# A change to a kernel

A Trainium2 kernel in raw Bass. Each change is traced through the code before it is run; then its result is given, and at the end why.

## The inputs

From the reference program:

~~~python
D_MODEL = 1024
BATCH = 1
SEQ = 1024
DEPTH = 1
CTX_LEN = 256
GRID_W = 64
N_MOD = 6
EPS = 1e-6
GLA_HEADS = 4
GLA_DK = 64
GLA_DV = 128
GLA_LR = 16
GLA_TAU = 16.0
GLA_CHUNK = 64
ML_HEADS = 4
ML_DH = 128
ML_CHUNK = 64
CONV_K = 3
N_GROUPS = 4
EXP_PER_GROUP = 8
N_EXPERTS = N_GROUPS * EXP_PER_GROUP
TOP_K = 2
D_EXPERT = 512
MOE_BLOCK = 128
GLA_QK_W = GLA_HEADS * GLA_DK
GLA_V_W = GLA_HEADS * GLA_DV
ML_W = ML_HEADS * ML_DH
MIX_W = GLA_V_W + ML_W
IN_SPLITS = (GLA_QK_W, GLA_QK_W, GLA_V_W, GLA_V_W, 2 * GLA_LR, 2 * ML_W, ML_W, ML_W, 2 * ML_HEADS, 2 * ML_HEADS)
IN_W = sum(IN_SPLITS)
MIX_WIDTH = 512
N_BRANCH = 4
MLA_HEADS = 8
QK_NOPE = 64
QK_ROPE = 32
V_HEAD = 64
Q_LORA = 384
KV_LORA = 256
ROPE_THETA = 10000.0
Q_BLOCK = 128
POOL_WINDOWS = (2, 4, 8, 16)
POOL_GROUP = MIX_WIDTH // 4
SSD_HEADS = 8
SSD_HEADDIM = 64
SSD_GROUPS = 2
SSD_STATE = 64
SSD_CHUNK = 128
CONV_WIDTH = 4
SSD_XBC = SSD_HEADS * SSD_HEADDIM + 2 * SSD_GROUPS * SSD_STATE
LRU_BLOCKS = 8
def setup_inputs(seed=0):
    out = dict(first_inputs(seed))
    for name, value in second_inputs(seed + 1).items():
        if name != "x":
            out[name + "_2"] = value
    return out
def setup_inputs(seed=0):
    import zlib
    import numpy as np
    out = dict(_drawn_inputs(seed))
    spreads = {}
    factors = {'ml_conv_b': 8.0,
     'ml_i_b': 8.0,
     'ml_norm_g': 3.014,
     'router_group_b': 3.49,
     'router_expert_b': 4.253,
     'q_norm_2': 8.0,
     'kv_norm_2': 8.0,
     'ssd_conv_b_2': 48.168,
     'ssd_d_2': 39.336,
     'lru_conv_b_2': 12.986,
     'lru_b_a_2': 200.0,
     'lru_b_i_2': 64.0,
     'g_ple_2': 200.0,
     'pool_scale_2': 5.961,
     'ssd_dt_bias_2': 64.0,
     'ssd_a_log_2': 8.0,
     'ssd_norm_2': 8.0,
     'lru_w_a_2': 2.925,
     'g_mlp_2': 3.628}
    for name, (base, spread) in spreads.items():
        noise = np.random.default_rng([zlib.crc32(name.encode()), seed]).standard_normal(out[name].shape)
        drawn = base * np.exp(spread * noise) if base else spread * noise
        out[name] = __import__('jax').numpy.asarray(drawn.astype(out[name].dtype))
    for name, factor in factors.items():
        out[name] = (out[name] * factor).astype(out[name].dtype)
    return out
~~~

## The kernel

This version passes the check below. Parts that the changes do not touch are left out, as marked.

~~~python
import math
from contextlib import ExitStack
import numpy as np
import concourse.bass as bass
from concourse import mybir
F32 = mybir.dt.float32
I32 = mybir.dt.int32
F32R = mybir.dt.float32r
U32 = mybir.dt.uint32
ALU = mybir.AluOpType
ACT = mybir.ActivationFunctionType
AX = mybir.AxisListType
P = 128
D = 1024
KD = D // P
SEQ, CTX = 1024, 256
# ... lines 17 to 19 left out
NCC, NCX = CTX // CH, SEQ // CH
NCH = NCC + NCX
GRID_W = 64
NEG = -1e30
BANK = 512
NE, NG, EG, DE = 32, 4, 8, 512
SLOT = 128
NBLK = SEQ * 2 // SLOT + NE
class Stage:
    def __init__(self, nc, name):
        self.nc, self.name, self.stack, self.used = nc, name, ExitStack(), []
# ... lines 31 to 39 left out
    def ps(self, name, shape=(P, BANK)):
        return self.stack.enter_context(self.nc.psum_tensor(f"{self.name}_{name}", list(shape), F32))
    def sem(self, name):
        self.used.append(self.nc.alloc_semaphore(f"{self.name}_{name}"))
        return self.used[-1]
    def sems(self, name, n):
        return [self.sem(f"{name}{i}") for i in range(n)]
class Steps:
    def __init__(self, eng, sem, n=0):
        self.eng, self.sem, self.n = eng, sem, n
    def then(self, ins):
        ins.then_inc(self.sem, 1)
        self.n = self.n + 1
        self.eng.wait_ge(self.sem, self.n)
def chunks_of(total, step=BANK):
    return [(a, min(step, total - a)) for a in range(0, total, step)]
def load(nc, name, pairs):
    with Stage(nc, name) as s:
        loaded = s.sem("loaded")
        with nc.Block() as block:
            @block.sync
            def _(sp):
                for dst, src in pairs:
                    sp.dma_start(dst, src).then_inc(loaded, 16)
                sp.wait_ge(loaded, 16 * len(pairs))
def product3(nc, out, w, x, first, last):
    nc.tensor.matmul(out, w[0], x[0], start=first, stop=False)
    nc.tensor.matmul(out, w[0], x[1], start=False, stop=False)
    return nc.tensor.matmul(out, w[1], x[0], start=False, stop=last)
# ... lines 69 to 74 left out
        self.low = [s.sb(f"low{j}", [P, size], F32R) for j in range(2)]
        self.w_in, self.rounded, self.split, self.used = s.sems("w_in", 2), s.sem("rounded"), s.sems("split", 2), s.sems("used", 2)
    def load(self, sp):
        with sp.Fori(0, self.turns // 2) as i:
            for j in range(2):
                sp.wait_ge(self.split[j], i)
                sp.dma_start(self.raw[j][:], self.w[i * 2 + j]).then_inc(self.w_in[j], 16)
# ... lines 82 to 92 left out
    def tile(self, j, k):
        return self.high[j][:, k * P:(k + 1) * P], self.low[j][:, k * P:(k + 1) * P]
GLA_H, GLA_DK, GLA_DV, LR = 4, 64, 128, 16
ML_H, ML_D = 4, 128
# ... lines 97 to 104 left out
        self.nc, self.A, self.C, self.h, self.mod = nc, A, C, (hh, hl), C["mod"]
        self.cs, self.bias = s.sb("cs", [P, KD, 2]), s.sb("bias", [P, 6 * KD])
# ... lines 107 to 111 left out
        self.pm, self.ps, self.slab = banks[0], banks[1:4], banks[4:8]
        self.x_in, self.w_in, self.low = s.sems("h_x_in", 3), s.sems("h_w_in", self.RING), s.sems("h_low", 2)
# ... lines 114 to 116 left out
        self.moved, self.turned = s.sem("h_moved"), s.sem("h_turned")
# ... lines 118 to 132 left out
        S = self.nc.scalar
# ... lines 134 to 172 left out
        V, st = self.nc.vector, Steps(dve, self.own)
# ... lines 174 to 221 left out
    def ready(self, pe, i):
        for x in range(2):
            pe.wait_ge(self.low[x], KD // 2 * (i + 1))
# ... lines 225 to 229 left out
        self.nc, self.A, self.R, self.h, self.banks = nc, A, R, (hh, hl), banks
# ... lines 231 to 233 left out
        self.raw, self.high, self.low = ([s.sb(f"{n}{j}", [P, D], dt) for j in range(2)] for n, dt in (("raw", F32), ("high", F32R), ("low", F32R)))
        self.one, self.ob = s.sb("one", [P, 1]), [s.sb(f"ob{j}", [P, BANK]) for j in range(3)]
        self.filled, self.begun, self.taken, self.rounded, self.turned, self.placed = (
            s.sem("z_" + n) for n in ("filled", "begun", "taken", "rounded", "turned", "placed"))
        self.w_in, self.split, self.used, self.stored = s.sems("w_in", 2), s.sems("split", 2), s.sems("used", 2), s.sems("z_stored", 3)
# ... lines 239 to 249 left out
    def load(self, sp, n):
        if n >= N_Z + 2:
            sp.wait_ge(self.modulated, 2 * (n - N_Z - 1))
        elif n >= 2:
            sp.wait_ge(self.split[n % 2], n // 2)
        sp.dma_start(self.raw[n % 2][:], self.A["w_in_s"][n] if n < N_Z else self.rest(n - N_Z)).then_inc(self.w_in[n % 2], 16)
# ... lines 256 to 317 left out
    def take(self, act, count, to=None):
        S = self.nc.scalar
# ... lines 320 to 362 left out
        self.nc, self.A, self.R, self.w, self.b = nc, A, R, w, b
# ... lines 364 to 366 left out
        self.consts, self.zeroed, self.summed, self.own, self.gated, self.stored = (
            s.sem("c_" + n) for n in ("consts", "zeroed", "summed", "own", "gated", "stored"))
        self.steps = 0
    def load(self, sp):
        for dst, src in ((self.w, "conv_w"), (self.b, "conv_b")):
            sp.dma_start(dst[:], self.A[src]).then_inc(self.consts, 16)
# ... lines 373 to 381 left out
        r0, r1 = (lo - CTX) // GRID_W, (a + m - CTX) // GRID_W
# ... lines 383 to 385 left out
        V, j, rows = self.nc.vector, n % 2, self.ROWS
        st = Steps(dve, self.own, self.steps)
# ... lines 388 to 408 left out
    def constants(s):
        return (s.sb("fac", [P, NCH, 2, 2, 3]), s.sb("up", [P, 2, P]), s.sb("upb", [P, 4]), s.sb("f", [P, 3, NCH]),
                s.sb("cv_w", [P, GridConv.TILES, 9]), s.sb("cv_b", [P, GridConv.TILES]))
    def __init__(self, nc, s, q, A, R, Z, pa, pk, pst, C, constants):
        self.nc, self.A, self.R, self.Z, self.pa, self.pk, self.pst, self.C = nc, A, R, Z, pa, pk, pst, C
# ... lines 414 to 436 left out
    def load(self, sp):
        for dst, src in ((self.up[:], self.A["gla_up_w"]), (self.upb[:], self.A["gla_up_b"])):
            sp.dma_start(dst, src).then_inc(self.got, 16)
        self.conv.load(sp)
# ... lines 441 to 445 left out
        V, st = self.nc.vector, Steps(dve, self.own)
# ... lines 447 to 486 left out
        S, u = self.nc.scalar, self.u
# ... lines 488 to 492 left out
        S, g, u, f = self.nc.scalar, self.g, self.u, self.f
# ... lines 494 to 547 left out
        V = self.nc.vector
        st = Steps(dve, self.own, self.done + 3 * n)
# ... lines 550 to 562 left out
        for half in range(2):
# ... lines 564 to 591 left out
class Memory:
    W = ML_D + 1
    def __init__(self, nc, s, q, A, R, Z, banks, C, earlier):
        self.nc, self.A, self.R, self.Z, self.C, self.earlier = nc, A, R, Z, C, earlier
        self.X, self.Q, self.EQ, self.EX = banks[0:4:2], banks[1:4:2], banks[4], banks[5]
        self.banks = [banks[0], banks[1], banks[4]]
# ... lines 598 to 609 left out
        (self.zeroed, self.got, self.exped, self.rows, self.turned, self.own, self.read, self.in_, self.start, self.o_done, self.den_read, self.stepped, self.updated) = (
            s.sem("m_" + n) for n in ("zeroed", "got", "exped", "rows", "turned", "own", "read", "in", "start", "o_done", "den_read", "stepped", "updated"))
        self.decayed, self.fourth, self.given = s.sem("m_decayed"), s.sem("m_fourth"), s.sem("m_given")
        self.rows_up, self.args, self.exps, self.qk_done, self.kt_done, self.q_in, self.weighed, self.kw_done, self.gave, self.arg_own, self.stored = (
            s.sems("m_" + n, 2) for n in ("rows_up", "args", "exps", "qk_done", "kt_done", "q_in", "weighed", "kw_done", "gave", "arg_own", "stored"))
# ... lines 615 to 625 left out
        V, st = self.nc.vector, Steps(dve, self.own)
        ig, fg, t, unit = self.ig, self.fg, self.t, self.unit
# ... lines 628 to 659 left out
        S = self.nc.scalar
# ... lines 661 to 666 left out
        S = self.nc.scalar
# ... lines 668 to 730 left out
        S, Z = self.nc.scalar, self.Z
# ... lines 732 to 748 left out
    def vector(self, dve):
        V, H, W = self.nc.vector, ML_H, self.W
# ... lines 751 to 754 left out
        scale = ML_D ** -0.5
# ... lines 756 to 759 left out
        st = Steps(dve, self.own, self.steps)
# ... lines 761 to 774 left out
                    st.then(V.tensor_tensor(self.arg[d][:], self.arg[d][:], self.C["cut"][:, d].unsqueeze(1).broadcast_to([P, H, CH]), ALU.min))
# ... lines 776 to 821 left out
def first_scans(nc, A, R, mod, C):
    with Stage(nc, "zs") as s:
# ... lines 824 to 827 left out
        constants = Linear.constants(s)
# ... lines 829 to 834 left out
        turned = [pst[:, 0], pst[:, 1]]
# ... lines 836 to 955 left out
class Bridge:
    H, NO, NW, NB, NT, NU = 8, 3, 3, 2, 3, 2 * KD
    def __init__(self, nc, A, R, C):
        self.nc, self.A, self.R, self.C, self.mod = nc, A, R, C, C["mod"]
# ... lines 960 to 969 left out
        self.raw_in, self.x_in = m.sems("raw_in", 3), m.sems("x_in", 2)
# ... lines 971 to 980 left out
        self.x1 = [s.sb(f"x1{j}", [P, BANK]) for j in range(self.NT)]
# ... lines 982 to 993 left out
        self.banks, self.lb, self.sm = [s.ps(f"b{j}") for j in range(self.NB)], s.ps("lb"), s.ps("sm")
# ... lines 995 to 1005 left out
    def half(self, c):
        return slice(c * BANK, (c + 1) * BANK)
    def sums_up_to(self, u):
        return (KD - 1) * (u // KD) + u % KD
    def load(self, sp):
        A, R = self.A, self.R
# ... lines 1012 to 1026 left out
        def residual(u):
            if u >= self.NT:
                sp.wait_ge(self.x1_out[u % self.NT], 16 * (u // self.NT))
                sp.wait_ge(self.x1_sq, u - self.NT + 1)
            sp.dma_start(self.x1[u % self.NT][:], A["xT"][:, u % KD, self.half(u // KD)]).then_inc(self.x1_in[u % self.NT], 16)
# ... lines 1032 to 1075 left out
    def gpsimd(self, pool):
        G = self.nc.gpsimd
        def gains(c):
# ... lines 1079 to 1081 left out
        def low(u):
            pool.wait_ge(self.w_high, u + 1)
            if u >= self.NW:
                pool.wait_ge(self.used, u - self.NW + 1)
            G.tensor_tensor(self.wl[u % self.NW][:], self.wraw[u % 2][:], self.wh[u % self.NW][:].bitcast(F32), ALU.subtract).then_inc(self.split, 1)
# ... lines 1087 to 1111 left out
    def tensor(self, pe):
        T, C, mod = self.nc.tensor, self.C, self.mod
        E = NG + NE
        def turn(c):
            pe.wait_ge(self.normed, c + 1)
            if c >= 2:
                pe.wait_ge(self.gated, c - 1)
            for n in range(KD):
                mm = T.transpose(self.pt[c % 2][:, n // 4, n % 4 * CH:(n % 4 + 1) * CH], self.y[c % 2][:, n * CH:(n + 1) * CH], C["ident"][:])
            mm.then_inc(self.turned, 1)
        def unit(u):
# ... lines 1123 to 1129 left out
            cut, j = self.half(u // KD), u % self.NW
# ... lines 1131 to 1134 left out
        def spread():
            pe.wait_ge(self.left, NCX)
            for k in range(KD):
                mm = T.matmul(self.pt[0][:, k // 4, k % 4 * P:(k % 4 + 1) * P], mod[:, 3 * KD + k, 0:1].broadcast_to([P, P]), C["ident"][:], start=True, stop=True)
            mm.then_inc(self.spread, 1)
# ... lines 1140 to 1223 left out
    def scalar(self, act):
        S = self.nc.scalar
        def square(c):
            act.wait_ge(self.added, c + 1)
            S.activation(self.out[c % self.NO][:, 1], self.out[c % self.NO][:, 0], ACT.Square).then_inc(self.squared, 1)
# ... lines 1229 to 1239 left out
        def round_(c):
            act.wait_ge(self.gated, c + 1)
            S.activation(self.mixh[:, :, c * CH:(c + 1) * CH], self.t[c % 2][:], ACT.Copy).then_inc(self.rounded, 1)
# ... lines 1243 to 1251 left out
        def squared(u):
# ... lines 1253 to 1351 left out
    def vector(self, dve):
        V, mod, H = self.nc.vector, self.mod, self.H
        st = Steps(dve, self.own)
# ... lines 1355 to 1363 left out
        def bias():
            dve.wait_ge(self.biased, 1)
            V.tensor_tensor(self.rb[:], self.banks[1][:, 0:NG + NE], self.rb[:], ALU.add).then_inc(self.bias_read, 1)
        def add(c):
            o = self.out[c % self.NO]
            dve.wait_ge(self.o_in[c], 32)
            V.tensor_tensor(o[:, 0], o[:, 0], o[:, 1], ALU.add).then_inc(self.added, 1)
# ... lines 1371 to 1389 left out
        def low(c):
            at = slice(c * CH, (c + 1) * CH)
            dve.wait_ge(self.rounded, c + 1)
            V.tensor_tensor(self.mixl[:, :, at], self.t[c % 2][:], self.mixh[:, :, at].bitcast(F32), ALU.subtract).then_inc(self.left, 1)
        def x1(u):
# ... lines 1395 to 1404 left out
        def mean(c):
            r = self.rc[:, 4 * c:4 * c + 4]
            dve.wait_ge(self.summed, c + 1)
            V.tensor_scalar(r, self.sm[:, 0:4], 1.0 / D, EPS, ALU.mult, ALU.add).then_inc(self.x_meant, 1)
            dve.wait_ge(self.x_rooted, c + 1)
            V.reciprocal(r, r).then_inc(self.x_inverted, 1)
# ... lines 1411 to 1457 left out
        def weigh(c):
            s, wt = slice(4 * c, 4 * c + 4), self.C["wt"]
            dve.wait_ge(self.soft, c + 1)
            st.then(V.tensor_reduce(self.gs[:, s], self.e5[:, s, 0:NG], AX.X, ALU.add))
            st.then(V.tensor_scalar(self.t8[:, s], self.e5[:, s, NG], 1.0, None, ALU.add))
            st.then(V.tensor_tensor(self.gs[:, s], self.gs[:, s], self.t8[:, s], ALU.mult))
            st.then(V.reciprocal(wt[:, s, 0], self.gs[:, s]))
            st.then(V.tensor_tensor(wt[:, s, 1], wt[:, s, 0], self.e5[:, s, NG], ALU.mult))
# ... lines 1466 to 1594 left out
def experts(nc, A, R, C, B):
    U = 4 * D
    with Stage(nc, "ex") as s:
        owner, pairs, raw_in, x_in = B.owner, B.pairs, B.raw_in, B.x_in
# ... lines 1599 to 1604 left out
        px, py, pg, pu, pt = s.ps("px", [P, 2 * BANK]), s.ps("py", [P, 2 * BANK]), s.ps("pg"), s.ps("pu"), s.ps("pt")
        carry = s.sb("carry", [P, 1])
        idx_in, scattered, stored = s.sem("idx_in"), s.sem("scattered"), s.sems("stored", 2)
        (carried, rounded, left, used, turned, xh_done, xl_done, silu, hid_done, h_turned, hh_done, hl_done, taken) = (s.sem(n) for n in (
            "carried", "rounded", "left", "used", "turned", "xh_done", "xl_done", "silu", "hid_done", "h_turned", "hh_done", "hl_done", "taken"))
        turn = lambda t: t.rearrange("p (k t) -> p k t", t=P)
        half = lambda t, x: t[:, x * 2 * D:(x + 1) * 2 * D]
        with nc.Block() as block:
# ... lines 1613 to 1615 left out
            def _(sp):
                def unit(m, slot, e, part):
                    if not isinstance(m, int) or m >= 3:
                        sp.wait_ge(left, m * 2 - 4)
                    sp.dma_start(raw[slot][:], A["expert_w"][e * 3 + part]).then_inc(raw_in[slot], 16)
# ... lines 1621 to 1657 left out
            def _(pe):
# ... lines 1659 to 1663 left out
                def up(u, out, start, j, halves=(0, 1)):
                    for x_ in halves:
                        pe.wait_ge(left, start + x_ + 1)
                        for k in range(4 * x_, 4 * x_ + 4):
                            cut = slice(k * DE, (k + 1) * DE)
# ... lines 1669 to 1679 left out
                with pe.Fori(0, n) as i:
                    for j in range(2):
# ... lines 1682 to 1692 left out
                        for x_ in range(2):
                            pe.wait_ge(left, b * 6 + (7 + x_))
                            for k in range(2 * x_, 2 * x_ + 2):
                                for g in range(2):
                                    cut = slice(k * D + g * BANK, k * D + (g + 1) * BANK)
# ... lines 1698 to 1750 left out
            def _(dve):
                V = nc.vector
                def low(u, slot, order, x_):
                    dve.wait_ge(rounded, order + 1)
                    V.tensor_tensor(half(wl[u], x_), half(raw[slot], x_), half(wh[u], x_).bitcast(F32), ALU.subtract).then_inc(left, 1)
# ... lines 1756 to 1764 left out
                with dve.Fori(0, n) as i:
                    for j in range(2):
# ... lines 1767 to 1774 left out
                        V.tensor_tensor(hl[:], turn(pt[:]), hh[:].bitcast(F32), ALU.subtract).then_inc(hl_done, 1)
# ... lines 1776 to 1779 left out
def first_block(nc, A, R, C):
    with Stage(nc, "b1") as s:
        mod = C["mod"]
        C["blanked"], C["cleared"] = s.sem("blanked"), s.sem("cleared")
        first_scans(nc, A, R, mod, C)
        with Stage(nc, "moe") as m:
            B = Bridge(nc, A, R, C)
# ... lines 1787 to 1790 left out
            with Stage(nc, "br") as s:
                B.room(s)
                with nc.Block() as block:
                    @block.sync
                    def _(sp):
                        B.load(sp)
# ... lines 1797 to 1809 left out
MH, NOPE, ROPE, VH = 8, 64, 32, 64
# ... lines 1811 to 1822 left out
class Join:
    NR = 3
    def __init__(self, nc, s, q, A, R, C, high, rest, gains, banks):
        self.nc, self.A, self.R, self.C, self.h, self.gains = nc, A, R, C, (high, rest), gains
        self.dest, self.wt, self.mod = C["dest"], C["wt"], C["mod"]
        self.x = q.sb("x", [P, KD, SEQ])
        self.r = [[q.sb(f"r{j}{k}", [P, D]) for k in range(2)] for j in range(self.NR)]
        self.y, self.sq = ([q.sb(f"{n}{j}", [P, D]) for j in range(2)] for n in ("y", "sq"))
        self.hy = [q.sb(f"hy{j}", [P, BANK]) for j in range(4)]
# ... lines 1832 to 1851 stand in the diff
            sp.dma_start(self.R["xa"][k], self.x[:, k, :]).then_inc(self.stored, 16)
        self.over(sp)
    def over(self, eng):
        eng.wait_ge(self.stored, 16 * KD)
    def gather(self, pool, t):
        if t >= self.NR:
            pool.wait_ge(self.mixed, t - self.NR + 1)
        for k in range(2):
            self.nc.gpsimd.indirect_dma_start(out=self.r[t % self.NR][k][:], out_offset=None, in_=self.R["yrows"],
                                              in_offset=bass.IndirectOffsetOnAxis(ap=self.dest[:, t, k:k + 1], axis=0)).then_inc(self.got[t % self.NR], 16)
    def cut(self, c):
# ... lines 1863 to 1894 stand in the diff
                V.scalar_tensor_tensor(xs, self.pt[t % 2][k // 4][:, k % 4 * P:(k % 4 + 1) * P], self.mod[:, 5 * KD + k, 0:1], xs, ALU.mult, ALU.add).then_inc(self.added, 1)
        def mean(c):
            v, v2, ts = self.v[:, 4 * c:4 * c + 4], self.v2[:, 4 * c:4 * c + 4], self.ps[:, 8 * c:8 * c + 8].rearrange("p (t s) -> p t s", s=2)
            dve.wait_ge(self.summed, 4 * c + 4)
            V.tensor_scalar(v2, ts, 1.0 / D, None, ALU.mult).then_inc(self.meant, 1)
            dve.wait_ge(self.meant, 3 * c + 1)
            V.tensor_scalar(v[:, :, 0], v2[:, :, 0], EPS, None, ALU.add).then_inc(self.meant, 1)
            dve.wait_ge(self.meant, 3 * c + 2)
            V.scalar_tensor_tensor(v[:, :, 1], v[:, :, 0], EPS, v2[:, :, 1], ALU.mult, ALU.add).then_inc(self.meant, 1)
            dve.wait_ge(self.rooted, c + 1)
            V.reciprocal(v2, v).then_inc(self.inverted, 1)
        def scale(c, k):
# ... lines 1907 to 1934 stand in the diff
                x = self.x[:, k, self.cut(c)]
                ins = V.scalar_tensor_tensor(x, x, self.gf[:, k:k + 1], self.pf[c][:], ALU.mult, ALU.mult)
# ... lines 1937 to 1942 stand in the diff
                act.wait_ge(self.summed, t - 1)
            S.activation(self.sq[t % 2][:].rearrange("p (k t) -> p k t", t=P), self.x[:, :, t * P:(t + 1) * P], ACT.Square).then_inc(self.squared, 1)
        def root(c):
            act.wait_ge(self.meant, 3 * c + 3)
            S.activation(self.v[:, 4 * c:4 * c + 4], self.v[:, 4 * c:4 * c + 4], ACT.Sqrt).then_inc(self.rooted, 1)
# ... lines 1948 to 1967 stand in the diff
            if t >= 2:
                pe.wait_ge(self.added, KD * (t - 1))
            for k in range(KD):
                mm = T.transpose(self.pt[t % 2][k // 4][:, k % 4 * P:(k % 4 + 1) * P], self.y[t % 2][:, k * P:(k + 1) * P], C["ident"][:])
            mm.then_inc(self.turned, 1)
        def sums(t):
# ... lines 1974 to 1979 stand in the diff
        def spread(out, c, x):
            for t in range(4 * c, 4 * c + 4):
# ... lines 1982 to 2002 stand in the diff
        self.W = Weights(nc, s, A["w_ug"], D, N_UG)
        self.ob = [s.sb(f"ob{j}", [P, SEQ]) for j in range(2)]
        self.begun, self.taken, self.stored = s.sem("begun"), s.sem("u_taken"), s.sems("u_stored", 2)
        self.made = self.moved = 0
    def load(self, sp, n):
        if n < N_UG:
            if n >= 2:
                sp.wait_ge(self.W.split[n % 2], n // 2)
            sp.dma_start(self.W.raw[n % 2][:], self.W.w[n]).then_inc(self.W.w_in[n % 2], 16)
    def fill(self, pool):
        self.nc.gpsimd.memset(self.W.one[:], 1.0).then_inc(self.W.filled, 1)
    def halve(self, pool, n):
        W, g, j = self.W, self.nc.gpsimd, n % 2
        pool.wait_ge(W.filled, 1)
        pool.wait_ge(W.w_in[j], 16 * (n // 2 + 1))
        if n >= 2:
            pool.wait_ge(W.used[j], n // 2)
# ... lines 2020 to 2039 stand in the diff
            n, c = divmod(m, 2)
            if c:
                act.wait_ge(self.W.used[n % 2], n // 2 + 1)
            else:
                act.wait_ge(self.begun, n + 1)
# ... lines 2045 to 2054 left out
class Rope:
    def __init__(self, nc, s, A):
        self.nc, self.A = nc, A
        self.cos, self.sin, self.swap = s.sb("cos", [P, SEQ]), s.sb("sin", [P, SEQ]), s.sb("swap", [P, P])
        self.got, self.angled, self.own, self.done = s.sem("r_got"), s.sem("r_angled"), s.sem("r_own"), s.sem("r_done")
    def room(self, q):
        self.pos, self.inv = q.sb("pos", [P, SEQ], I32), q.sb("inv", [P, 1])
    def load(self, sp):
        sp.dma_start(self.pos[:], self.A["positions"].broadcast_to([P, SEQ])).then_inc(self.got, 16)
        sp.dma_start(self.inv[:], self.A["rope_inv"]).then_inc(self.got, 16)
        sp.dma_start(self.swap[:], self.A["swap"]).then_inc(self.got, 16)
    def vector(self, dve):
        V, st, cosf, sinf = self.nc.vector, Steps(dve, self.own), self.cos, self.sin
        dve.wait_ge(self.got, 48)
# ... lines 2069 to 2072 left out
        st.then(V.tensor_scalar(cosf[:], cosf[:], ROUND, None, ALU.subtract))
# ... lines 2074 to 2088 left out
class Recurrence:
    HALVES = 4
    def __init__(self, nc, s, q, A, R, F, banks):
        self.nc, self.A, self.R, self.F, self.ps = nc, A, R, F, banks
# ... lines 2093 to 2095 left out
        self.xc, self.r, self.it = ([q.sb(f"{n}{j}", [P, SEQ]) for j in range(2)] for n in ("xc", "r", "it"))
        self.wa, self.wi, self.cw = q.sb("wa", [P, 4, P]), q.sb("wi", [P, 4, P]), q.sb("cw", [P, 4, 4])
        self.cb, self.ba, self.bi, self.lam, self.sp8 = (q.sb(n, [P, 4]) for n in ("cb", "ba", "bi", "lam", "sp8"))
        (self.got, self.convd, self.summed, self.gated, self.ready, self.own, self.stored, self.done, self.act_own, self.gelued) = (
            s.sem("l_" + n) for n in ("got", "convd", "summed", "gated", "ready", "own", "stored", "done", "act_own", "gelued"))
        self.x_in, self.g_in = s.sem("l_x_in"), s.sem("l_g_in")
    def constants(self, sp):
        for p_, q_ in ((self.wa, "lru_w_a"), (self.wi, "lru_w_i"), (self.cw, "lru_conv_w"), (self.cb, "lru_conv_b"), (self.ba, "lru_b_a"),
                       (self.bi, "lru_b_i"), (self.lam, "lru_lambda")):
            sp.dma_start(p_[:], self.A[q_]).then_inc(self.got, 16)
    def load(self, sp, n):
        if n < 8:
            self.F.landed(sp, n)
            if n % 2:
                sp.wait_ge(self.g_in, 16 * (n // 2))
                sp.dma_start(self.g[n // 2][:], self.R["u"][n]).then_inc(self.g_in, 16)
            else:
                sp.wait_ge(self.x_in, 16 * (n // 2))
                sp.dma_start(self.x[n // 2][:, 3:], self.R["u"][n]).then_inc(self.x_in, 16)
    def vector(self, dve):
        V, st = self.nc.vector, Steps(dve, self.own)
# ... lines 2117 to 2146 left out
    def tensor(self, pe):
        self.F.multiply(pe, 4)
        for n in range(4):
            pe.wait_ge(self.convd, n + 1)
            if n:
                pe.wait_ge(self.gated, 4 * n)
            for c in range(4):
                w = self.wa if c < 2 else self.wi
                self.nc.tensor.matmul(self.ps[c][:], w[:, n, :], self.xc[n % 2][:, c % 2 * BANK:(c % 2 + 1) * BANK], start=True, stop=True).then_inc(self.summed, 1)
            self.F.multiply(pe, self.HALVES)
    def scalar(self, act):
        S, a, t, sp8 = self.nc.scalar, self.a, self.t, self.sp8
# ... lines 2159 to 2188 left out
class Pooling:
    def __init__(self, nc, s, q, A, R, F, banks, buf):
        self.nc, self.A, self.R, self.F, self.ps, self.buf = nc, A, R, F, banks, buf
# ... lines 2192 to 2194 left out
        self.got, self.u_in, self.pooled, self.summed, self.own, self.moved = (
            s.sem("p_" + n) for n in ("got", "u_in", "pooled", "summed", "own", "moved"))
        self.stored = s.sems("p_stored", 2)
    def constants(self, sp):
        for a, b in ((self.inv[:], self.A["pool_inv"].rearrange("(o g) t -> o g t", o=1).broadcast_to([P, 4, PAD])),
                     (self.w[:], self.A["w_pool"]), (self.sc[:], self.A["pool_scale"])):
            sp.dma_start(a, b).then_inc(self.got, 16)
    def load(self, sp, n):
        if U_POOL <= n < U_POOL + 4:
            self.F.landed(sp, n)
            sp.wait_ge(self.u_in, 16 * (n - U_POOL))
            sp.dma_start(self.u[:, n - U_POOL, PAD:], self.R["u"][n]).then_inc(self.u_in, 16)
# ... lines 2207 to 2222 left out
    def tensor(self, pe):
        self.F.multiply(pe, 4)
        for g in range(4):
            pe.wait_ge(self.pooled, g + 1)
            if g >= 2:
                pe.wait_ge(self.moved, 2 * (g - 1))
            for c in range(2):
                self.nc.tensor.matmul(self.ps[2 * (g % 2) + c][:], self.w[:, g, :], self.d[g % 2][:, c * BANK:(c + 1) * BANK], start=True, stop=True).then_inc(self.summed, 1)
            self.F.multiply(pe, 1)
# ... lines 2232 to 2244 left out
class StateSpace:
# ... lines 2246 to 2264 left out
    def load(self, sp, n):
# ... lines 2266 to 2345 left out
    def tensor(self, pe):
        mm_, ps, C = self.nc.tensor.matmul, self.ps, self.C
        turn = self.nc.tensor.transpose
# ... lines 2349 to 2465 left out
class Attention:
# ... lines 2467 to 2487 left out
    def tensor(self, pe):
        mm_, ps, C, turn, F = self.nc.tensor.matmul, self.ps, self.C, self.nc.tensor.transpose, self.F
# ... lines 2490 to 2523 left out
        def ready(h):
            pe.wait_ge(self.rotated, h + 2)
            pe.wait_ge(self.k_done, 2 * h + 2)
# ... lines 2527 to 2578 left out
    def scalar(self, act):
# ... lines 2580 to 2611 left out
        def weigh(n):
            w = (n % self.QB + 1) * P
            act.wait_ge(self.maxed, n + 1)
            for x, (a, m) in enumerate(chunks_of(w)):
                ins = S.activation(self.pr[n % 2][:, a:a + m], ps[x][:, 0:m], ACT.Exp, bias=self.mx[n % 2][:, 1:2], scale=self.SCALE,
                                   accum_out=self.sm[n % 2][:, x:x + 1])
            ins.then_inc(self.exped, 1)
# ... lines 2619 to 2650 left out
    def vector(self, dve):
# ... lines 2652 to 2693 left out
        for n in range(MH * self.QB):
            h, b = divmod(n, self.QB)
# ... lines 2696 to 2714 left out
def mixers(nc, A, R, C, h, gains):
    with Stage(nc, "m") as s:
        banks = [s.ps(f"b{j}") for j in range(8)]
        F, rope = Projection(nc, s, A, R, h, banks[5:8]), Rope(nc, s, A)
        with Stage(nc, "jn") as q:
            F.join = join = Join(nc, s, q, A, R, C, *h, gains, banks)
# ... lines 2721 to 2723 left out
            with Stage(nc, "po") as q2:
                pool = Pooling(nc, s, q2, A, R, F, banks, lru.room[0:2])
        with Stage(nc, "sd") as q:
            ssd = StateSpace(nc, s, q, A, R, F, banks, C, (lru, pool))
        with Stage(nc, "at") as q:
            att = Attention(nc, s, q, A, R, F, banks, C, rope, (ssd,))
# ... lines 2730 to 2738 stand in the diff
                join.store(sp)
                sp.wait_ge(rope.done, 2)
                lru.constants(sp)
                for n in range(N_UG):
                    if n >= 2:
                        F.load(sp, n + 2)
                    F.store(sp, n)
                    lru.load(sp, n)
                    if n == U_POOL - 1:
                        pool.constants(sp)
                    pool.load(sp, n)
                    ssd.load(sp, n)
# ... lines 2751 to 2753 left out
            @block.gpsimd
            def _(pool_):
                F.fill(pool_)
                join.gpsimd(pool_, lambda n: F.halve(pool_, n))
                for n in range(2, N_UG):
# ... lines 2759 to 2765 stand in the diff
                att.tensor(pe)
                F.multiply(pe, N_UG * 2)
            @block.scalar
            def _(act):
                join.scalar(act)
# ... lines 2771 to 2777 left out
            def _(dve):
                join.vector(dve)
                rope.vector(dve)
                join.over(dve)
# ... lines 2782 to 2786 left out
def merge(nc, A, R, high, rest):
    with Stage(nc, "me") as s:
        turns = 4 * KD // 2
        W = Weights(nc, s, A["w_branch"], D, turns)
# ... lines 2791 to 2795 left out
        y_in, y_high, y_low, g_in, gated, summed, weighed, added, rounded, left = (
            s.sem("y_in"), s.sem("y_high"), s.sem("y_low"), s.sems("g_in", 4), *(s.sem(n) for n in ("gated", "summed", "weighed", "added", "acc_rounded", "left")))
        total = 4 * KD
        with nc.Block() as block:
# ... lines 2800 to 2802 left out
            def _(sp):
                sp.dma_start(yr[:], y_of(BRANCHES[0])).then_inc(y_in, 16)
                for n in range(total):
                    if n % 2 == 0:
                        i = n // 2
                        if i >= 2:
                            sp.wait_ge(W.split[i % 2], i // 2)
                        sp.dma_start(W.raw[i % 2][:], W.w[i]).then_inc(W.w_in[i % 2], 16)
                    if n >= 4:
                        sp.wait_ge(weighed, n - 3)
                    sp.dma_start(g[n % 4][:], R["gates"][BRANCHES[n // KD] * KD + n % KD]).then_inc(g_in[n % 4], 16)
# ... lines 2814 to 2817 left out
            def _(pool):
                W.halve(pool)
            @block.tensor
            def _(pe):
                for n in range(total):
                    b, i = n // KD, n // 2
                    pe.wait_ge(W.split[i % 2], i // 2 + 1)
                    if n >= 4:
                        pe.wait_ge(weighed, n - 3)
                    for c in range(2):
                        cut = slice(c * BANK, (c + 1) * BANK)
# ... lines 2829 to 2857 left out
                def low(b):
                    for k in range(4):
                        dve.wait_ge(y_high, 4 * b + k + 1)
                        V.tensor_tensor(yl[b % 2][:, k], yr[:, k], yh[b % 2][:, k].bitcast(F32), ALU.subtract).then_inc(y_low, 1)
# ... lines 2862 to 2888 left out
def second_block(nc, A, R, C, out):
    tiles_of = lambda r: r.rearrange("k p t -> p k t")
    with Stage(nc, "b2") as s:
        gains = s.sb("gains", [P, 4, KD])
# ... lines 2893 to 2896 left out
class Tail:
    NB, NW, NHID = 6, 3, KD + 1
# ... lines 2899 to 2955 left out
    def load(self, sp):
        half = lambda c: slice(c * BANK, (c + 1) * BANK)
# ... lines 2958 to 2973 left out
    def low(self, pool):
        for u in range(len(self.units)):
            m = self.width(u)
            pool.wait_ge(self.rounded, u + 1)
            if u >= self.NW:
                pool.wait_ge(self.used, u - self.NW + 1)
            self.nc.gpsimd.tensor_tensor(self.wl[u % self.NW][:, 0:m], self.raw[u % 2][:, 0:m], self.wh[u % self.NW][:, 0:m].bitcast(F32), ALU.subtract).then_inc(self.split, 1)
    def tensor(self, pe):
        for u, (kind, c, q, n) in enumerate(self.units):
            cut = slice(c * BANK, (c + 1) * BANK)
# ... lines 2984 to 3022 left out
    def scalar(self, act):
# ... lines 3024 to 3036 left out
        for u, (kind, c, q, n) in enumerate(self.units):
            b, cut = self.banks[u % self.NB], slice(c * BANK, (c + 1) * BANK)
# ... lines 3039 to 3068 left out
    def vector(self, dve):
        V = self.nc.vector
        for i, part in enumerate(self.p):
            cut = slice(i % 2 * BANK, (i % 2 + 1) * BANK)
# ... lines 3073 to 3079 left out
        def mean(j):
            dve.wait_ge(self.sums, j + 1)
            if j:
                dve.wait_ge(self.scaled, min(j, 4) * KD)
            if j == 5:
                dve.wait_ge(self.final, KD)
            V.tensor_scalar(self.rs[:], self.pn[:], 1.0 / D, EPS, ALU.mult, ALU.add).then_inc(self.meant, 1)
            dve.wait_ge(self.rooted, j + 1)
            V.reciprocal(self.rs[:], self.rs[:]).then_inc(self.inverted, 1)
        def scale(j, k):
# ... lines 3090 to 3103 left out
        def remainder(j, k):
            cut = slice(j % 2 * BANK, (j % 2 + 1) * BANK)
# ... lines 3106 to 3162 left out
SCRATCH = dict(z_small=(64, TOT), z_g=(KD, P, SEQ), mqk=(8, P, TOT), og=(2, SEQ, 512), om=(2, SEQ, 512),
               x1=(KD, P, SEQ), h2rows=(SEQ, D), yrows=(NBLK * SLOT, D),
# ... lines 3165 to 3233 left out
def lay_out_second(I, A):
# ... lines 3235 to 3247 left out
    half = ROPE // 2
# ... lines 3249 to 3292 left out
~~~

## The check

Each version is built for the chip and then run in the instruction-level simulator with its race detector on. The run must end, and the outputs must be finite and agree with the reference within bounds. A version can fail by a data race, a semaphore race, a deadlock, NaN or inf, wrong values, a read of memory that it has not written, or a refusal by the build. The simulator fills memory that was never written with NaN and refuses most reads of bytes that still belong to an earlier tile. The race detector takes semaphore waits and drains, with what follows from them, as order. Queue order serves between TensorE's matmuls and transposes, except in the row-tile case below; on another engine it does not order a compute instruction's write after an earlier compute instruction's read, whatever the distance. It also counts as data races, when nothing orders them, two engines on one PSUM bank and 32-partition quadrant, reads included; two matmuls from different row tiles of one tiling mode into one bank and quadrant; and two Pool instructions in which different Q7 cores both read or both write the same 16 partitions, the cores being counted from each operand's start partition. A wait on an engine's compute instruction covers its earlier compute instructions. Most reads of SBUF or PSUM bytes last written under another tensor's name are refused, padding included.

## Change 1, to the kernel above

~~~diff
--- before.py
+++ after.py
@@ -1832,20 +1832,25 @@
         self.gf, self.gg, self.w2 = q.sb("gf", [P, KD]), q.sb("gg", [P, KD]), q.sb("w2", [P, KD, 2])
         self.v, self.v2 = q.sb("v", [P, NCX, 2]), q.sb("v2", [P, NCX, 2])
         self.pt = [banks[0:2], banks[2:4]]
-        self.ps, self.pr, self.pf = banks[4], banks[5:7], banks[0:2]
-        self.got, self.x_in = s.sems("j_got", self.NR), s.sems("j_x_in", 2)
-        (self.g_in, self.own, self.mixed, self.turned, self.added, self.squared, self.summed, self.meant, self.rooted, self.inverted, self.spread, self.scaled,
+        self.ps, self.pr, self.pf = banks[4], (banks[7], banks[2]), banks[0:2]
+        self.got, self.x_in = s.sems("j_got", self.NR), s.sems("j_x_in", 4)
+        (self.g_in, self.own, self.weighed, self.mixed, self.turned, self.added, self.squared, self.summed, self.meant, self.rooted, self.inverted, self.spread, self.scaled,
          self.h_high, self.ended, self.stored) = (s.sem("j_" + n) for n in (
-             "g_in", "own", "mixed", "turned", "added", "squared", "summed", "meant", "rooted", "inverted", "spread", "scaled", "h_high", "ended", "stored"))
-        self.h_low = s.sems("j_h_low", 2)
+             "g_in", "own", "weighed", "mixed", "turned", "added", "squared", "summed", "meant", "rooted", "inverted", "spread", "scaled", "h_high", "ended", "stored"))
+        self.low_even, self.low_odd, self.g_rest = s.sem("j_low_even"), s.sem("j_low_odd"), s.sem("j_g_rest")
     def load(self, sp):
-        for c in range(2):
-            cut = slice(c * BANK, (c + 1) * BANK)
-            sp.dma_start(self.x[:, :, cut], self.R["x1"].rearrange("k p t -> p k t")[:, :, cut]).then_inc(self.x_in[c], 16)
-            if c == 0:
-                sp.dma_start(self.gf[:], self.A["final_g"]).then_inc(self.g_in, 16)
-                for n, g in enumerate(("g_mix", "g_mlp", "g_ple", "g_final")):
-                    sp.dma_start(self.gains[:, n, :], self.A[g]).then_inc(self.g_in, 16)
+        sp.dma_start(self.gf[:], self.A["final_g"]).then_inc(self.g_in, 16)
+        sp.dma_start(self.gains[:, 0, :], self.A["g_mix"]).then_inc(self.g_in, 16)
+        self.residual(sp, 0)
+        self.residual(sp, 1)
+    def residual(self, sp, q):
+        cut = slice(q * 2 * P, (q + 1) * 2 * P)
+        sp.dma_start(self.x[:, :, cut], self.R["x1"].rearrange("k p t -> p k t")[:, :, cut]).then_inc(self.x_in[q], 16)
+    def load_rest(self, sp):
+        self.residual(sp, 2)
+        self.residual(sp, 3)
+        for n, g in enumerate(("g_mlp", "g_ple", "g_final")):
+            sp.dma_start(self.gains[:, 1 + n, :], self.A[g]).then_inc(self.g_rest, 16)
     def store(self, sp):
         for k in range(KD):
             sp.wait_ge(self.ended, k + 1)
@@ -1863,32 +1868,33 @@
         return slice(c * BANK, (c + 1) * BANK)
     def low(self, ns, eng, c, k):
         eng.wait_ge(self.h_high, c * KD + k + 1)
-        ns.tensor_tensor(self.h[1][:, k, self.cut(c)], self.hy[k % 4][:], self.h[0][:, k, self.cut(c)].bitcast(F32), ALU.subtract).then_inc(self.h_low[c], 1)
+        ns.tensor_tensor(self.h[1][:, k, self.cut(c)], self.hy[k % 4][:], self.h[0][:, k, self.cut(c)].bitcast(F32), ALU.subtract).then_inc(
+            self.low_odd if k % 2 else self.low_even, 1)
     def gpsimd(self, pool, halve):
         for t in range(NCX):
             self.gather(pool, t)
-            if t == self.NR - 1:
+            if t == 4:
                 halve(0)
+            if t == 6:
                 halve(1)
-        for k in range(KD):
-            self.low(self.nc.gpsimd, pool, 0, k)
+        for c in range(2):
+            for k in range(1, KD, 2):
+                self.low(self.nc.gpsimd, pool, c, k)
     def vector(self, dve):
         V, st = self.nc.vector, Steps(dve, self.own)
         at = lambda t: slice(t * P, (t + 1) * P)
-        dve.wait_ge(self.g_in, 80)
-        st.then(V.tensor_tensor(self.gg[:], self.gf[:], self.gains[:, 0, :], ALU.mult))
-        st.then(V.memset(self.w2[:], 1.0))
-        st.then(V.tensor_tensor(self.w2[:, :, 1], self.gf[:], self.gf[:], ALU.mult))
+        def constants():
+            dve.wait_ge(self.g_in, 32)
+            st.then(V.tensor_tensor(self.gg[:], self.gf[:], self.gains[:, 0, :], ALU.mult))
+            st.then(V.memset(self.w2[:], 1.0))
+            st.then(V.tensor_tensor(self.w2[:, :, 1], self.gf[:], self.gf[:], ALU.mult))
         def mix(t):
-            r0, r1 = self.r[t % self.NR]
             dve.wait_ge(self.got[t % self.NR], 32 * (t // self.NR + 1))
-            if t >= 2:
-                dve.wait_ge(self.turned, t - 1)
-            st.then(V.tensor_scalar(self.y[t % 2][:], r0[:], self.wt[:, t, 0:1], None, ALU.mult))
-            V.scalar_tensor_tensor(self.y[t % 2][:], r1[:], self.wt[:, t, 1:2], self.y[t % 2][:], ALU.mult, ALU.add).then_inc(self.mixed, 1)
+            dve.wait_ge(self.weighed, t + 1)
+            V.scalar_tensor_tensor(self.y[t % 2][:], self.r[t % self.NR][1][:], self.wt[:, t, 1:2], self.y[t % 2][:], ALU.mult, ALU.add).then_inc(self.mixed, 1)
         def add(t):
-            if t % 4 == 0:
-                dve.wait_ge(self.x_in[t // 4], 16)
+            if t % 2 == 0:
+                dve.wait_ge(self.x_in[t // 2], 16)
             dve.wait_ge(self.turned, t + 1)
             for k in range(KD):
                 xs = self.x[:, k, at(t)]
@@ -1907,28 +1913,39 @@
             if c == 0 and k == 0:
                 dve.wait_ge(self.added, KD * 4)
             if c or k >= 4:
-                dve.wait_ge(self.h_low[c if k >= 4 else 0], k - 3 if k >= 4 else KD)
+                dve.wait_ge(self.low_odd if k % 2 else self.low_even, 4 * c + k // 2 - 1 if k >= 4 else k // 2 + 3)
             dve.wait_ge(self.spread, 4 * c + 4)
             V.scalar_tensor_tensor(self.hy[k % 4][:], self.x[:, k, self.cut(c)], self.gg[:, k:k + 1], self.pr[c][:], ALU.mult, ALU.mult).then_inc(self.scaled, 1)
+        def half(c):
+            for k in range(KD + 1):
+                if k < KD:
+                    scale(c, k)
+                if k % 2:
+                    self.low(V, dve, c, k - 1)
         mix(0)
+        constants()
         mix(1)
         add(0)
-        for t in range(2, NCX):
-            mix(t)
-            add(t - 1)
-            if t == 5:
-                mean(0)
-            if t >= 6:
-                for k in range(4 * (t - 6), 4 * (t - 6) + 4):
-                    scale(0, k)
-        add(NCX - 1)
+        mix(2)
+        add(1)
+        mix(3)
+        add(2)
+        add(3)
+        mix(4)
+        mean(0)
+        mix(5)
+        half(0)
+        add(4)
+        mix(6)
+        add(5)
+        mix(7)
+        add(6)
+        add(7)
         mean(1)
-        for k in range(KD + 1):
-            if k < KD:
-                scale(1, k)
-            if k:
-                self.low(V, dve, 1, k - 1)
-        dve.wait_ge(self.h_low[1], KD)
+        half(1)
+        dve.wait_ge(self.low_even, KD)
+        dve.wait_ge(self.low_odd, KD)
+        dve.wait_ge(self.g_rest, 48)
         dve.wait_ge(self.spread, 16)
         for k in range(KD):
             for c in range(2):
@@ -1937,6 +1954,11 @@
             ins.then_inc(self.ended, 1)
     def scalar(self, act):
         S = self.nc.scalar
+        def weigh(t):
+            act.wait_ge(self.got[t % self.NR], 32 * (t // self.NR + 1))
+            if t >= 2:
+                act.wait_ge(self.turned, t - 1)
+            S.activation(self.y[t % 2][:], self.r[t % self.NR][0][:], ACT.Identity, bias=0.0, scale=self.wt[:, t, 0:1]).then_inc(self.weighed, 1)
         def square(t):
             act.wait_ge(self.added, KD * (t + 1))
             if t >= 2:
@@ -1948,20 +1970,25 @@
         def round_(c, k):
             act.wait_ge(self.scaled, c * KD + k + 1)
             S.activation(self.h[0][:, k, self.cut(c)], self.hy[k % 4][:], ACT.Copy).then_inc(self.h_high, 1)
-        for t in range(5):
+        weigh(0)
+        weigh(1)
+        for t in range(3):
+            weigh(t + 2)
             square(t)
+        square(3)
+        weigh(5)
         root(0)
-        square(5)
-        for k in range(4):
+        for k in range(KD):
             round_(0, k)
-        square(6)
-        for k in range(4, KD):
-            round_(0, k)
-        square(7)
+        weigh(6)
+        square(4)
+        weigh(7)
+        for t in range(5, NCX):
+            square(t)
         root(1)
         for k in range(KD):
             round_(1, k)
-    def tensor(self, pe):
+    def tensor(self, pe, unit):
         T, C = self.nc.tensor, self.C
         def turn(t):
             pe.wait_ge(self.mixed, t + 1)
@@ -1974,6 +2001,8 @@
             pe.wait_ge(self.squared, t + 1)
             if t == 4:
                 pe.wait_ge(self.meant, 1)
+            if t == 0:
+                pe.wait_ge(self.own, 3)
             for k in range(KD):
                 mm = T.matmul(self.ps[:, 2 * t:2 * t + 2], self.sq[t % 2][:, k * P:(k + 1) * P], self.w2[:, k, :], start=k == 0, stop=k == KD - 1)
             mm.then_inc(self.summed, 1)
@@ -1982,21 +2011,30 @@
                 T.matmul(out[:, t % 4 * P:(t % 4 + 1) * P], self.v2[:, t, x:x + 1].broadcast_to([P, P]), C["ident"][:], start=True, stop=True).then_inc(self.spread, 1)
         turn(0)
         turn(1)
-        sums(0)
-        for t in range(2, NCX):
+        for t in range(2, 4):
+            sums(t - 2)
             turn(t)
-            if t == 6:
-                pe.wait_ge(self.inverted, 1)
-                spread(self.pr[0], 0, 1)
-            sums(t - 1)
-        sums(NCX - 1)
+        sums(2)
+        sums(3)
+        turn(4)
+        pe.wait_ge(self.inverted, 1)
+        spread(self.pr[0], 0, 1)
+        turn(5)
+        unit(0)
+        turn(6)
+        turn(7)
+        sums(4)
+        sums(5)
+        unit(2)
+        sums(6)
+        sums(7)
         pe.wait_ge(self.inverted, 2)
         spread(self.pr[1], 1, 1)
         pe.wait_ge(self.added, KD * NCX)
         for c in range(2):
             spread(self.pf[c], c, 0)
-    def ready(self, pe, c):
-        pe.wait_ge(self.h_low[c], KD)
+    def ready(self, pe, c, k):
+        pe.wait_ge(self.low_odd if k % 2 else self.low_even, 4 * c + k // 2 + 1)
 class Projection:
     def __init__(self, nc, s, A, R, h, banks):
         self.nc, self.R, self.h, self.total, self.banks = nc, R, h, 2 * N_UG, banks
@@ -2020,20 +2058,24 @@
         g.tensor_tensor(W.high[j][:], W.raw[j][:], W.one[:].broadcast_to([P, D]), ALU.mult).then_inc(W.rounded, 1)
         pool.wait_ge(W.rounded, n + 1)
         g.tensor_tensor(W.low[j][:], W.raw[j][:], W.high[j][:].bitcast(F32), ALU.subtract).then_inc(W.split[j], 1)
+    AHEAD = (0, 2)
+    def unit(self, pe, m):
+        n, c = divmod(m, 2)
+        cut = slice(c * BANK, (c + 1) * BANK)
+        if c == 0:
+            pe.wait_ge(self.W.split[n % 2], n // 2 + 1)
+        if m >= len(self.banks):
+            pe.wait_ge(self.taken, m - len(self.banks) + 1)
+        for k in range(KD):
+            if n == 0:
+                self.join.ready(pe, c, k)
+            mm = product3(self.nc, self.banks[m % len(self.banks)][:], self.W.tile(n % 2, k), (self.h[0][:, k, cut], self.h[1][:, k, cut]),
+                          k == 0, k == KD - 1)
+        mm.then_inc(self.W.used[n % 2] if c else self.begun, 1)
     def multiply(self, pe, count=1):
         for m in range(self.made, min(self.made + count, self.total)):
-            n, c = divmod(m, 2)
-            cut = slice(c * BANK, (c + 1) * BANK)
-            if n == 0:
-                self.join.ready(pe, c)
-            if c == 0:
-                pe.wait_ge(self.W.split[n % 2], n // 2 + 1)
-            if m >= len(self.banks):
-                pe.wait_ge(self.taken, m - len(self.banks) + 1)
-            for k in range(KD):
-                mm = product3(self.nc, self.banks[m % len(self.banks)][:], self.W.tile(n % 2, k), (self.h[0][:, k, cut], self.h[1][:, k, cut]),
-                              k == 0, k == KD - 1)
-            mm.then_inc(self.W.used[n % 2] if c else self.begun, 1)
+            if m not in self.AHEAD:
+                self.unit(pe, m)
             self.made += 1
     def take(self, act, count=1):
         for m in range(self.moved, min(self.moved + count, self.total)):
@@ -2730,9 +2772,10 @@
         with nc.Block() as block:
             @block.sync
             def _(sp):
+                join.load(sp)
                 F.load(sp, 0)
-                join.load(sp)
                 F.load(sp, 1)
+                join.load_rest(sp)
                 rope.load(sp)
                 F.load(sp, 2)
                 F.load(sp, 3)
@@ -2759,7 +2802,7 @@
                     F.halve(pool_, n)
             @block.tensor
             def _(pe):
-                join.tensor(pe)
+                join.tensor(pe, lambda m: F.unit(pe, m))
                 lru.tensor(pe)
                 pool.tensor(pe)
                 ssd.tensor(pe)
~~~

### Trace

1. The diff, hunk by hunk.
- `__init__`: `pr` moves from banks 5, 6 to banks 7, 2. `x_in` grows to four. `weighed`, `low_even`, `low_odd` and `g_rest` are new; `h_low` goes.
- `load`/`residual`/`load_rest`: x arrives in four 256-token pieces, and three of the gains move to `g_rest`.
- `low`: increments by parity of k. `gpsimd`: `halve(0)` at t=4, `halve(1)` at t=6, then the odd lows of both halves.
- `vector`: the first product moves to ScalarE, constants come after `mix(0)`, and there is a new order with `half(c)`.
- `scalar`: `weigh(t)` is new. `tensor`: new order, with `unit(0)` and `unit(2)` inside it.
- `Projection`: `unit`, with `AHEAD` skipped in `multiply`. `mixers`: new SP order, and a lambda for `unit`.

2. Is the new ScalarE instruction legal and fed? It reads r (SBUF fp32), takes `wt[:, t, 0:1]` as a [P,1] scale and bias 0.0, and writes y. The Trainium skill's ScalarE page gives `func(scale * in + bias)` with per-partition pointer operands, so Identity yields w0·r0. `wt` was filled by `weigh` in the earlier stage.

3. Buffer y[t%2]. `weigh(t)` waits `turned >= t-1`: weigh(2) waits 1, weigh(5) waits 4, weigh(7) waits 6. Each means that turn(t-2) has read the slot, and that turn had waited for mix(t-2). `mix(t)` waits `weighed >= t+1`, and turn(t) waits `mixed >= t+1`. Closed.

4. Buffer r, now read by two engines. gather(3) waits `mixed >= 1`. mix(0) waited `weighed >= 1`, so the ScalarE read of r[0][0] is finished too. gather(6) waits 4 and gather(7) waits 5, likewise. Can increments of `got[0]` race? gather(3) increments only after both waits for 32 have passed, since weigh(0) leads to mix(0) and on to `mixed`. Ordered.

5. Constants. `g_in` gets exactly two DMAs, so 32 is full. The three `st.then` bring `own` to 3; no other step uses it now, and PE waits `own >= 3` before the first read of `w2`. Scale's read of `gg` follows the Vector queue's own waits. `g_rest` 48 is three DMAs.

6. x. add(0), add(2), add(4), add(6) wait x_in[0..3], and piece q covers tokens 256q to 256q+255, which are tiles 2q and 2q+1. Square reads one tile, after `added >= 8(t+1)`.

7. Is there a deadlock in the first half?
- Vector: mix0, constants, mix1, add0 (turned 1), mix2 (weighed 3), add1 (turned 2), mix3 (weighed 4).
- ScalarE: weigh0, 1, 2, square0 (added 8), weigh3, square1 (added 16), weigh4, square2 (added 24, summed 1), square3 (added 32, summed 2), weigh5, root0.
- PE: turn0, turn1, sums0 (squared 1), turn2 (mixed 3, added 8), sums1, turn3 (mixed 4, added 16), sums2, sums3, turn4.

weigh3 needs only square0, which needs add0. sums1 needs square1, which needs add1. add3 needs turn3, behind sums1. mix4 needs weigh4, which comes after square1. mean0 needs summed 4, hence square3, hence add3, already issued. mean0 then waits `rooted`, and ScalarE reaches root0 after weigh5, which needs turned 4 and gather(5). gather(5) needs mixed 3 and sits behind halve(0), fed by the unconditional `F.load(sp, 0)`. All advance.

8. The middle. PE: turn4 (mixed 5), inverted 1, spread into bank 7, turn5 (mixed 6, added 32), unit0. Vector does mix5 before half(0), so turn5 is fed. ScalarE rounds the eight pieces before weigh6. Pool reaches its lows after gather(7), which needs mixed 5, already met by mix4. After half(0): add4 (turned 5), mix6 (weigh6: turned 5), add5 (turned 6), mix7. weigh7 follows square4, which needs added 40 (add4) and summed 3. turn6 needs mixed 7 and added 40; turn7 needs mixed 8 and added 48. add6 and add7 then follow.

9. The end. sums4 (squared 5, meant 1), sums5 (squared 6; square5 needs summed 4), unit2 (split[1] from halve(1), already past). square6 needs summed 5, square7 needs summed 6. sums7 gives 8, then mean1, root1, spread, half(1). No cycle.

10. The hy ring, depth 4. scale(0,4) waits even ≥ 1, which low(0) raised at k=1. scale(0,5) waits odd ≥ 1; k=6 and 7 wait 2. For c=1: k=0 waits even 3, low(0,4) being the third; k=1 waits odd 3; k=2 and 3 wait 4, lows 6 and 7; k=4 waits 5, low(1,0). Each low waited `h_high`, so the rounding has read hy as well. Even is raised only by Vector and odd only by Pool, so no two engines fill one count. In `half`, k=8 issues nothing, and low 6 was issued at k=7; the final waits of 8 and 8 are met.

11. Does unit(0) read finished h? `ready(0,k)` asks `k//2+1` of the right parity: k=6 needs even 4, k=7 needs odd 4. unit(2) has no `ready`, but it uses the same half behind unit(0) on PE. unit(1) asks 4+k//2+1, up to 8. unit(3) has no wait of its own for half 1, yet unit(1) precedes it.

12. PSUM. unit(2) writes bank 7, which scale(0,·) reads on Vector, and it has no `taken` wait. Can it collide? unit(0) waited for all eight lows, each behind `h_high` and thus `scaled`, so every read of bank 7 is finished. Bank 2 holds pt[1][0]; spread(pr[1]) waits inverted 2, and that Vector instruction follows add(7), the last read. pf takes banks 0 and 1 after added 64. sums4 writes bank 4 only after `meant >= 1`, the one instruction that reads ps. turn5 overwrites banks 2 and 3 after added 32. unit(0) in bank 5 no longer meets pr.

13. Counters. Units 0 and 2 raise `begun` to 1 and 2, in the order `take` expects. unit(1) raises used[0]. unit(3) returns to bank 5 after `taken >= 1`. `multiply` counts the skipped units in `made`, so later numbering holds. halve(2) waits used[0] ≥ 1, which unit(1) gives.

14. SP. join.load, F.load 0 and 1, and load_rest wait on nothing in the join; F.load 2 and 3 wait on the two halves. Later reuse of join memory waits `ended`, behind even 8, odd 8 and spread 16; summed 8 covers PE's reads of sq. The last writes into x come after every square. The banks handed to `lru` stand in left-out lines; its matmuls wait `convd`, raised by Vector after the join is finished.

15. Weighing. Semaphores grow by only a few; the total cannot be formed from the printed lines. The riskiest new access is unit(2) writing bank 7 after the Vector reads of pr[0]; `self.join.ready(pe, c, k)` inside unit(0) closes it. The long cross-engine order in steps 7 to 9 has no cycle. The forecast is a pass.

Verdict before the run: it passes the check (chance of passing: 88 in 100).

### Result

The version passed the check. It also gave the right result on a Trainium2 chip.

## Why change 1 passed

A near version failed with a semaphore race:

~~~text
SemaphoreRace: DVE (I-15100) waits for semaphore $124 m_j_g_in >= 32, which can be met by SP (I-8346) (incremented it to 16), SP (I-8347) (incremented it to 32) and also by SP (I-8355) (incremented it to 64), SP (I-8356) (incremented it to 80): on hardware the wait may pass after either.
~~~

From that version to this one:

~~~diff
--- before.py
+++ after.py
@@ -1833,10 +1833,10 @@
         self.v, self.v2 = q.sb("v", [P, NCX, 2]), q.sb("v2", [P, NCX, 2])
         self.pt = [banks[0:2], banks[2:4]]
-        self.ps, self.pr, self.pf = banks[4], banks[5:7], banks[0:2]
+        self.ps, self.pr, self.pf = banks[4], (banks[7], banks[2]), banks[0:2]
         self.got, self.x_in = s.sems("j_got", self.NR), s.sems("j_x_in", 4)
         (self.g_in, self.own, self.weighed, self.mixed, self.turned, self.added, self.squared, self.summed, self.meant, self.rooted, self.inverted, self.spread, self.scaled,
          self.h_high, self.ended, self.stored) = (s.sem("j_" + n) for n in (
              "g_in", "own", "weighed", "mixed", "turned", "added", "squared", "summed", "meant", "rooted", "inverted", "spread", "scaled", "h_high", "ended", "stored"))
-        self.low_even, self.low_odd = s.sem("j_low_even"), s.sem("j_low_odd")
+        self.low_even, self.low_odd, self.g_rest = s.sem("j_low_even"), s.sem("j_low_odd"), s.sem("j_g_rest")
     def load(self, sp):
         sp.dma_start(self.gf[:], self.A["final_g"]).then_inc(self.g_in, 16)
@@ -1851,5 +1851,5 @@
         self.residual(sp, 3)
         for n, g in enumerate(("g_mlp", "g_ple", "g_final")):
-            sp.dma_start(self.gains[:, 1 + n, :], self.A[g]).then_inc(self.g_in, 16)
+            sp.dma_start(self.gains[:, 1 + n, :], self.A[g]).then_inc(self.g_rest, 16)
     def store(self, sp):
         for k in range(KD):
@@ -1946,4 +1946,5 @@
         dve.wait_ge(self.low_even, KD)
         dve.wait_ge(self.low_odd, KD)
+        dve.wait_ge(self.g_rest, 48)
         dve.wait_ge(self.spread, 16)
         for k in range(KD):
~~~

The easiest place to break was the split of the small loads. Vector reads `gf` and `gains[:, 0, :]` after `dve.wait_ge(self.g_in, 32)`, while SP later issues three more gain loads with no wait before them. In this version those three use `.then_inc(self.g_rest, 16)`. `g_in` therefore ends at 32, which only both early DMAs together can reach. `dve.wait_ge(self.g_rest, 48)` likewise needs all three later ones.

The near version put the same loads on `g_in`, for a total of 80. Its message names the wait for 32 and two of the later SP increments, to 64 and 80, as able to meet it. The Trainium skill's DMA page supplies the rule: a transfer's 16 increments arrive from engines that finish independently, so two DMAs in flight on one semaphore can fill each other's count. `gf` or the first gain could then still be stale. The older kernel also put five loads on `g_in`, but waited for the full 80.

The same near diff moves `pr` from `banks[5:7]` to `(banks[7], banks[2])`. With bank 5, `unit(0)` would have begun after the first even low while later `scale(0, k)` still read that bank. That is a likely bank conflict, not run, because the message reports only the semaphore. In this version `unit(2)` reaches bank 7 only after `unit(0)` has waited for all eight lows of half 0.

The trace in hindsight. The forecast was right. Step 5 decided it: "`g_in` gets exactly two DMAs, so 32 is full", and `g_rest` 48 is three. Step 12 closes the `pr` banks soundly.

Step 7 is false where it says "weigh3 needs only square0". `weigh(3)` also waits `turned >= 2`, from `act.wait_ge(self.turned, t - 1)`, and `got[0] >= 64`, from `32 * (t // self.NR + 1)`. `turn(1)` and `gather(3)` supply these, the latter after `mixed >= 1`, so no cycle arises.

Step 14 left the banks handed to `lru` to lines not printed. The pass settles that doubt for the simulator, and the stated chip run gave the right result.

To carry over. When a group of DMA loads on one semaphore is split into early and late ones and the early wait is lowered, check that every increment able to arrive before that wait passes belongs to the transfers it is meant to cover or is ordered after their increments.
